# A change to a kernel

A Trainium2 kernel in Tile. Each change is traced through the code before it is run; then its result is given, and at the end why.

## The inputs

From the reference program:

~~~python
D_MODEL = 1024
BATCH = 1
SEQ = 2048
DEPTH = 1
ATTN_HEADS = 8
KV_HEADS = 2
Q_PER_KV = ATTN_HEADS // KV_HEADS
HEAD_DIM = 64
D_ATTN = ATTN_HEADS * HEAD_DIM
D_KV = KV_HEADS * HEAD_DIM
WINDOW = 128
BLOCK = 128
NUM_BUCKETS = 32
MAX_DISTANCE = 128
D_SSM = 512
SSM_GROUP = 16
N_SSM_GROUPS = D_SSM // SSM_GROUP
SSM_STATE = 64
N_DIRS = 2
N_BRANCHES = 2
EPS = 1e-6
NEG_INF = -1e30
D_IN = D_ATTN + 2 * D_KV + D_ATTN + 2 * D_SSM + N_BRANCHES * D_MODEL
SPLITS = (D_ATTN,
          D_ATTN + D_KV,
          D_ATTN + 2 * D_KV,
          2 * D_ATTN + 2 * D_KV,
          2 * D_ATTN + 2 * D_KV + D_SSM,
          2 * D_ATTN + 2 * D_KV + 2 * D_SSM)
kernel_name = "hybrid_gated_swa_s5_block"
_drawn_inputs = setup_inputs
def setup_inputs(seed: int = 0) -> dict:
    key = jax.random.key(seed)
    ks = jax.random.split(key, 24)
    nrm = lambda k, shape, scale: jax.random.normal(k, shape, jnp.float32) * scale
    L, G, P, C = DEPTH, N_SSM_GROUPS, SSM_STATE, SSM_GROUP
    a_im_init = math.pi * jnp.arange(P, dtype=jnp.float32)
    return {
        "x": nrm(ks[0], (BATCH, SEQ, D_MODEL), 1.0),
        "norm_gain": 1.0 + nrm(ks[1], (L, D_MODEL), 0.02),
        "w_in": nrm(ks[2], (L, D_MODEL, D_IN), D_MODEL ** -0.5),
        "b_gate": nrm(ks[3], (L, N_BRANCHES * D_MODEL), 0.02),
        "attn_sink": nrm(ks[4], (L, ATTN_HEADS), 0.5),
        "rel_bias_table": nrm(ks[5], (NUM_BUCKETS, ATTN_HEADS), 0.5),
        "ssm_a_re": -0.5 + nrm(ks[6], (L, N_DIRS, G, P), 0.01),
        "ssm_a_im": a_im_init + nrm(ks[7], (L, N_DIRS, G, P), 0.01),
        "ssm_log_dt": jax.random.uniform(ks[8], (L, N_DIRS, G), jnp.float32,
                                         math.log(1e-3), math.log(1e-1)),
        "ssm_b_re": nrm(ks[9], (L, N_DIRS, G, P, C), (2 * C) ** -0.5),
        "ssm_b_im": nrm(ks[10], (L, N_DIRS, G, P, C), (2 * C) ** -0.5),
        "ssm_c_re": nrm(ks[11], (L, N_DIRS, G, C, P), (2 * P) ** -0.5),
        "ssm_c_im": nrm(ks[12], (L, N_DIRS, G, C, P), (2 * P) ** -0.5),
        "ssm_d": nrm(ks[13], (L, D_SSM), 1.0),
        "w_glu": nrm(ks[14], (L, D_SSM, D_SSM), D_SSM ** -0.5),
        "b_glu": nrm(ks[15], (L, D_SSM), 0.02),
        "w_branch_attn": nrm(ks[16], (L, D_ATTN, D_MODEL), D_ATTN ** -0.5),
        "w_branch_ssm": nrm(ks[17], (L, D_SSM, D_MODEL), D_SSM ** -0.5),
        "w_out": nrm(ks[18], (L, D_MODEL, D_MODEL), D_MODEL ** -0.5),
        "final_norm_gain": 1.0 + nrm(ks[19], (D_MODEL,), 0.02),
    }
def setup_inputs(seed=0):
    import zlib
    import numpy as np
    out = dict(_drawn_inputs(seed))
    spreads = {}
    factors = {'norm_gain': 8.0,
     'b_gate': 21.74,
     'attn_sink': 8.0,
     'rel_bias_table': 3.25,
     'ssm_a_re': 64.0,
     'ssm_a_im': 46.2,
     'ssm_log_dt': 46.528,
     'ssm_b_re': 64.0,
     'ssm_b_im': 64.0,
     'ssm_c_re': 64.0,
     'ssm_c_im': 63.936,
     'b_glu': 40.097,
     'final_norm_gain': 8.044}
    for name, (base, spread) in spreads.items():
        noise = np.random.default_rng([zlib.crc32(name.encode()), seed]).standard_normal(out[name].shape)
        drawn = base * np.exp(spread * noise) if base else spread * noise
        out[name] = __import__('jax').numpy.asarray(drawn.astype(out[name].dtype))
    for name, factor in factors.items():
        out[name] = (out[name] * factor).astype(out[name].dtype)
    return out
~~~

## The kernel

This version passes the check below. Parts that the changes do not touch are left out, as marked.

~~~python
from contextlib import ExitStack
import concourse.bass as bass
import concourse.tile as tile
from concourse import mybir
from concourse._compat import with_exitstack
F32 = mybir.dt.float32
F32R = mybir.dt.float32r
I32 = mybir.dt.int32
BF16 = mybir.dt.bfloat16
AF = mybir.ActivationFunctionType
ALU = mybir.AluOpType
AX = mybir.AxisListType
PSUM = bass.MemoryType.PSUM
DRAM = bass.MemoryType.DRAM
S = 2048
D = 1024
KD = 8
BLK = 512
NBLK = 4
COL_Q, COL_K, COL_V, COL_ZA, COL_U, COL_ZS, COL_G = 0, 512, 640, 768, 1280, 1792, 2304
# ... lines 21 to 29 stand in the diff
SCAN_SLOT = 0.994
FIRST = 1.711
LAG = 3
@with_exitstack
def kernel_body(
    ctx: ExitStack,
    tc: tile.TileContext,
    x, norm_gain, w_in, b_gate, attn_sink, rel_bias_table, ssm_a_re, ssm_a_im,
# ... lines 38 to 42 left out
):
    nc = tc.nc
    V, A, Q, PE = nc.vector, nc.scalar, nc.gpsimd, nc.tensor
# ... lines 46 to 48 left out
    dram = ctx.enter_context(tc.tile_pool(name="dram", bufs=1, space=DRAM))
    def scratch(name, shape):
        if dbg and name in dbg:
            return dbg[name]
        return dram.tile(shape, F32, name=name)
    uS = scratch("uS", [512, T, M])
    yS = scratch("yS", [512, T, M])
    qS = scratch("qS", [512, S])
    kS = scratch("kS", [128, S])
    vS = scratch("vS", [S, 128])
# ... lines 59 to 64 left out
    zS = scratch("zS", [G // GB, 128, 15 * C])
    hS = scratch("hS", [2, 128, KD, BLK])
    const = ctx.enter_context(tc.tile_pool(name="const", bufs=1))
    wp = ctx.enter_context(tc.tile_pool(name="wp", bufs=1))
    h_pool = ctx.enter_context(ExitStack())
    stg = h_pool.enter_context(tc.tile_pool(name="stg", bufs=4))
    ps = ctx.enter_context(tc.tile_pool(name="ps", bufs=1, space=PSUM))
    PSB = {"pj": 3, "s1": 2, "s2": 2, "s3": 1}
# ... lines 73 to 75 left out
    def store(dst, src):
        stores.append((1, dst, src))
    def flush(all_=False):
        keep = []
        for n, d, s in stores:
            if n <= 0 or all_:
                A.dma_start(out=d, in_=s)
            else:
                keep.append((n - 1, d, s))
        stores[:] = keep
    HALF = "half"
    sides = []
    laters = []
    def later(n, f):
        laters.append((n, f))
    def tick():
        flush()
# ... lines 93 to 108 left out
    def add_side(gen, rate=1.0):
        sd = {"gen": gen, "rate": rate, "credit": 0.0, "done": False}
        sides.append(sd)
        return sd
# ... lines 113 to 118 left out
    def load_w(key, src, kt, cols, tag="raw", bufs=2):
        r = wp.tile([128, KD, 128], F32, tag=tag, name="raw", bufs=bufs)
        v = r.rearrange("p k c -> p (k c)")[:, 0:kt * cols].rearrange("p (k c) -> p k c", k=kt)
        nc.sync.dma_start(out=v, in_=src.rearrange("(k p) c -> p k c", p=128))
        wraw[key] = v
# ... lines 124 to 129 left out
    def split_w(key, kt, cols, tag="w", bufs=3, eng=Q):
# ... lines 131 to 143 left out
            r = wp.tile([128, KD, 128], F32, tag="raw", name="raw", bufs=2)
# ... lines 145 to 191 left out
    A.dma_start(out=ident, in_=c_ident)
# ... lines 193 to 195 left out
    A.dma_start(out=ngain, in_=norm_gain[0].rearrange("(k p) -> p k", p=128))
    hp = h_pool.enter_context(tc.tile_pool(name="hp", bufs=2))
    hblk = {}
    xt = {}
    def load_x(pool, b, tiles=range(4)):
# ... lines 201 to 206 left out
        A.activation(junk, xt[b, i], AF.Square, accum_out=ss[:, i:i + 1])
# ... lines 208 to 210 left out
    def make_h(pool, b):
        ss = pool.tile([128, 4], F32, tag="ss", name="ss", bufs=2)
        rs = pool.tile([128, 4], F32, tag="rs", name="rs", bufs=2)
        for i in range(4):
            square(pool, b, i, ss)
        yield
        stat(ss, rs, slice(0, 4))
        yield
        for i in range(4):
            V.tensor_scalar_mul(xt[b, i], xt[b, i], rs[:, i:i + 1])
        for _ in range(3):
            yield
        hh = hp.tile([128, KD, BLK], F32R, tag="hh", name="hh")
        hl = hp.tile([128, KD, BLK], F32R, tag="hl", name="hl")
        hblk[b] = (hh, hl)
        for k in range(KD):
            pt = bank("s1")
            for i in range(4):
                PE.transpose(pt[:, i * 128:(i + 1) * 128], xt[b, i][:, k * 128:(k + 1) * 128], ident)
            A.activation(hh[:, k], pt, AF.Copy, scale=ngain[:, k:k + 1])
            V.scalar_tensor_tensor(hl[:, k], pt, ngain[:, k:k + 1], hh[:, k].bitcast(F32), ALU.mult, ALU.subtract)
            yield
        for i in range(4):
            xt.pop((b, i))
    bg2 = const.tile([128, 16], F32, name="bg2")
    def load_bg2():
        A.dma_start(out=bg2, in_=b_gate[0].rearrange("(k p) -> p k", p=128))
# ... lines 238 to 242 left out
    def start(pool, keys, wsplit, wt):
# ... lines 244 to 256 left out
        hl = hp.tile([128, KD, BLK], F32R, tag="hl", name="hl")
# ... lines 258 to 301 left out
        evac(keys[0][0], keys[0][1], 0, pts[0])
# ... lines 303 to 309 left out
        evac(keys[1][0], keys[1][1], 0, pts[1])
        for i in range(4):
            xt.pop((0, i))
    def evac(kind, e, b, pt):
        tok = slice(b * BLK, (b + 1) * BLK)
        st = stg.tile([128, BLK], F32, tag="st", name="st")
        row = slice(e * 128, (e + 1) * 128)
        if kind == "u":
            sv = st.rearrange("p (j m) -> p j m", j=T)
            A.activation(sv, pt.rearrange("p (m j) -> p j m", j=T)[:, ::-1], AF.Copy)
            store(uS[row, :, b * 64:(b + 1) * 64], sv)
        elif kind == "k":
            A.activation(st, pt, AF.Copy)
            store(kS[:, tok], st)
        elif kind == "v":
            A.activation(st, pt, AF.Copy)
            def flip():
                p2 = bank("s2")
                for i in range(4):
                    PE.transpose(p2[:, i * 128:(i + 1) * 128], st[:, i * 128:(i + 1) * 128], ident)
                s2 = stg.tile([128, BLK], F32, tag="st", name="st")
                A.activation(s2, p2, AF.Copy)
                store(vS[tok, :].rearrange("(a p) c -> p a c", p=128), s2.rearrange("p (a c) -> p a c", a=4))
            later(2, flip)
        elif kind == "q":
            A.activation(st, pt, AF.Copy, scale=0.125)
            store(qS[row, tok], st)
        elif kind in ("za", "zs"):
# ... lines 338 to 340 left out
            store((zaS if kind == "za" else zsS)[row, tok], st)
        else:
            A.activation(st, pt, AF.Tanh, scale=0.5, bias=bg2[:, e:e + 1])
            store(gS[row, tok], st)
        tick()
    BASE = {"q": COL_Q, "k": COL_K, "v": COL_V, "za": COL_ZA, "u": COL_U, "zs": COL_ZS, "g": COL_G}
    def wcols(kind, e):
        c0 = BASE[kind] + e * 128
        return w_in[:, c0:c0 + 128]
    prm_pool = ctx.enter_context(ExitStack())
    prm = prm_pool.enter_context(tc.tile_pool(name="prm", bufs=1))
    wi_re = prm.tile([128, G, T], F32, name="wi_re")
    wi_im = prm.tile([128, G, T], F32, name="wi_im")
    wo_re = prm.tile([128, G, T], F32, name="wo_re")
    wo_im = prm.tile([128, G, T], F32, name="wo_im")
    NLEV = 8
    lv_re = prm.tile([128, G, NLEV], F32, name="lv_re")
    lv_sw = prm.tile([128, G, 2, NLEV], F32, name="lv_sw")
    bx_re = prm.tile([128, G + 1, C], F32, name="bx_re")
    bx_im = prm.tile([128, G + 1, C], F32, name="bx_im")
    bb_re, bb_im = bx_re[:, 0:G], bx_im[:, 0:G]
    cc_re = prm.tile([128, G, C], F32, name="cc_re")
# ... lines 363 to 368 stand in the diff
            n_[0] += 1
            return pool.tile(list(shape), dt, name=f"sm{n_[0]}")
        raw = sm((32, 3, 128))
        pw_re, pw_im = sm((128, G, T + 1)), sm((128, G, T + 1))
        for i, src in ((0, ssm_a_re), (1, ssm_a_im)):
            nc.sync.dma_start(out=raw[:, i].rearrange("g (d p) -> g d p", d=2), in_=src[0].rearrange("d g p -> g d p"))
        dt2 = sm((32, 2))
        nc.sync.dma_start(out=dt2, in_=ssm_log_dt[0].rearrange("d g -> g d"))
        for d in range(2):
            V.tensor_copy(raw[:, 2, d * 64:(d + 1) * 64], dt2[:, d:d + 1].to_broadcast([32, 64]))
        for src, dst in ((ssm_b_re, bb_re), (ssm_b_im, bb_im)):
# ... lines 380 to 382 left out
        for i, src in enumerate((ssm_c_re, ssm_c_im)):
# ... lines 384 to 390 left out
        Q.memset(dd, 0.0)
        for t in (bx_re, bx_im):
            Q.memset(t[:, G:], 0.0)
        for g in range(GB):
            nc.sync.dma_start(out=dd[g * 32:g * 32 + C], in_=ssm_d[0].rearrange("(i g c) -> g c i", g=GB, c=C)[g])
        yield 0.5
        pt = bank("s2")
        for i in range(3):
            PE.transpose(pt[:, i * 32:(i + 1) * 32], raw[:, i], ident[0:32, 0:32])
# ... lines 400 to 403 left out
        for i, dst in enumerate((cc_re, cc_im)):
            pt = bank("s2")
            for a in range(4):
                PE.transpose(pt[:, a * 128:(a + 1) * 128], craw[i][:, a], ident)
            A.activation(dst.rearrange("p g c -> p (g c)"), pt, AF.Copy)
# ... lines 409 to 412 left out
        def ts(o, a, s1, s2, o1, o2):
            if s2 is None:
                V.tensor_scalar(o, a, s1, None, o1)
            else:
                V.tensor_scalar(o, a, s1, s2, o1, o2)
# ... lines 418 to 422 left out
        def rnd(a, mul):
            o = ts(sm(), a, mul, MAGIC, ALU.mult, ALU.add)
            return ts(o, o, MAGIC, None, ALU.subtract, None)
# ... lines 426 to 495 left out
        tt(ci, ci, t2, ALU.subtract)
        tt(ci, ci, inv, ALU.mult)
        def cmul(or_, oi_, a, b):
# ... lines 499 to 504 left out
            tt(or_, t1, t2, ALU.subtract)
# ... lines 506 to 508 left out
        for i in range(2, T + 1):
            cmul(pw_re[:, :, i], pw_im[:, :, i], pw(i // 2), pw(i - i // 2))
        yield 8
        V.tensor_copy(lv_re[:, :, 0], pw_re[:, :, T])
        lv_im = lv_sw[:, :, 1]
        V.tensor_copy(lv_im[:, :, 0], pw_im[:, :, T])
# ... lines 515 to 518 left out
        f, b_ = slice(0, 64), slice(64, 128)
        for dst_i, dst_o, src in ((wi_re, wo_re, pw_re), (wi_im, wo_im, pw_im)):
            V.tensor_copy(dst_i[f], src[f, :, 0:T])
            V.tensor_copy(dst_i[b_], src[b_, :, T - 1::-1])
            V.tensor_copy(dst_o[f], src[f, :, 1:T + 1])
            V.tensor_copy(dst_o[b_], src[b_, :, T:0:-1])
        yield 8
        tb = [pool.tile([128, G, C], F32, tag=f"tb{i}", name=f"tb{i}") for i in range(4)]
        crb = cr.unsqueeze(2).to_broadcast([128, G, C])
        cib = ci.unsqueeze(2).to_broadcast([128, G, C])
        tt(tb[0], bb_re, crb, ALU.mult)
        tt(tb[1], bb_im, cib, ALU.mult)
        tt(tb[2], bb_re, cib, ALU.mult)
        tt(tb[3], bb_im, crb, ALU.mult)
# ... lines 533 to 560 stand in the diff
            wo = st[i]["wo"]
            A.activation(wo[1], wo[1], AF.Copy, scale=-1.0)
            ncc = pool.tile([128, GB, C], F32, tag="ncc", name="ncc", bufs=2)
            A.activation(ncc, cc_im[:, i * GB:(i + 1) * GB], AF.Copy, scale=-1.0)
# ... lines 565 to 587 stand in the diff
            g0 = i * GB
            s = st[i]
            wt = s["wt"]
            W = s["W"] = [pool.tile([128, 2, GB, 128], F32R, tag=t, name=t) for t in ("Wh", "Wl")]
            def low(n, pt):
                wh, wl = (t[:, n].rearrange("p g c -> p (g c)") for t in W)
                V.tensor_tensor(wl, pt, wh.bitcast(F32), ALU.subtract)
            last = None
            for n in range(2):
                pt = bank("s2")
                for g in range(GB):
                    PE.transpose(pt[:, g * 128:(g + 1) * 128], wt[n][:, g].rearrange("p j c -> p (j c)"), ident)
                if n == 1:
                    low(0, last)
                A.activation(W[0][:, n].rearrange("p g c -> p (g c)"), pt, AF.Copy)
                last = pt
                yield
            low(1, last)
        def zmat(i):
            g0 = i * GB
# ... lines 608 to 610 left out
            wo = s["wo"]
            Z = pool.tile([128, 15 * C], F32, tag="Z", name="Z")
            pf, pb = bank("s2"), bank("s2")
            def two(t, g):
                return t[:, g0 + g:g0 + g + 2].rearrange("p g c -> p (g c)")
            for d, pt, o0, c0 in ((f, pf, 16, 0), (b_, pb, 0, 16)):
                for n, bt in enumerate((bx_re, bx_im)):
                    for g in range(GB):
                        PE.matmul(
                            pt[g * 32:(g + 1) * 32, o0:o0 + 112], two(bt, g)[d],
                            wo[n][:, g].rearrange("p j c -> p (j c)")[d, c0:c0 + 112], start=n == 0, stop=n == 1,
                        )
                yield
            for n, (bt, ct) in enumerate(((bx_re, cc_re[:, g0:g0 + GB]), (bx_im, s["ncc"]))):
                for g in range(GB):
# ... lines 626 to 631 left out
            Mt = pool.tile([128, GB, 128], F32, tag="M", name="M")
            for g in range(GB):
                nc.sync.dma_start(
                    out=Mt[:, g],
                    in_=bass.AP(
                        tensor=zS.tensor, offset=zS.offset + (i * 128 + g * 32) * 15 * C,
                        ap=[[C, T], [15 * C, C], [1, 128]],
# ... lines 639 to 641 left out
        def inject(i):
            s = st[i]
            X = pool.tile([128, GB, 2, M + 2], F32, tag="X", name="X", bufs=2)
            s["X"] = X
            V.memset(X[:, :, :, 0:1], 0.0)
            for g in range(GB):
                pt = bank("s1").rearrange("p (r m) -> p r m", r=2)
                for n in range(2):
                    for m, (a, b) in enumerate(((0, 0), (0, 1), (1, 0))):
# ... lines 651 to 654 left out
        def scan(i):
            g0 = i * GB
            X = st[i]["X"]
            def fma(dst, src, lev, n):
                if n > 64:
                    for g in range(GB):
# ... lines 661 to 668 left out
                else:
                    sh = [128, GB, 2, n]
                    t = pool.tile([128, GB, 2, 64], F32, tag="ft", name="ft", bufs=1)[:, :, :, 0:n]
                    u = pool.tile([128, GB, 2, 64], F32, tag="fu", name="fu", bufs=1)[:, :, :, 0:n]
                    d, s_ = X[:, :, :, dst], X[:, :, :, src]
                    re = lv_re[:, g0:g0 + GB, lev:lev + 1].unsqueeze(2).to_broadcast(sh)
                    sw = lv_sw[:, g0:g0 + GB, :, lev:lev + 1].to_broadcast(sh)
# ... lines 676 to 679 left out
                    yield 0.25 + 4 * GB * 2 * n / 960.0
            TREE = 4
            for lev in range(TREE):
                s_ = 1 << lev
                n = M // (2 * s_)
                yield from fma(slice(2 * s_, M + 1, 2 * s_), slice(s_, M + 1 - s_, 2 * s_), lev, n)
            b = 1 << TREE
            for lev in range(TREE, NLEV):
                s_ = 1 << lev
                yield from fma(slice(b + s_, M + 1, b), slice(b, M + 1 - s_, b), lev, (M - s_) // b)
            for lev in range(TREE - 1, -1, -1):
                s_ = 1 << lev
                n = M // (2 * s_) - 1
                yield from fma(slice(3 * s_, M + 1, 2 * s_), slice(2 * s_, M + 1 - s_, 2 * s_), lev, n)
        def hcopy(i, half):
            X = st[i]["X"]
            gs = slice(half * 2, half * 2 + 2)
            st[i]["H"] = H = [pool.tile([128, 2, 2, M], F32R, tag=t, name=t) for t in ("Hh", "Hl")]
            for rows, xv in ((f, X[f, gs, :, 0:M]), (b_, X[b_, gs, :, M - 1::-1])):
                A.activation(H[0][rows], xv, AF.Copy)
            for rows, xv in ((f, X[f, gs, :, 0:M]), (b_, X[b_, gs, :, M - 1::-1])):
                V.tensor_tensor(H[1][rows], xv, H[0][rows].bitcast(F32), ALU.subtract)
        def emit(i, half):
            s = st[i]
            H = s["H"]
            pt = bank("s1")
            for j in range(2):
                g = half * 2 + j
                o = pt[:, j * M:(j + 1) * M]
                for m, (a, b) in enumerate(((0, 0), (0, 1), (1, 0))):
                    PE.matmul(o, s["M"][a][:, g], s["U"][half][b][:, j], start=m == 0, stop=False)
                for n in range(2):
                    for m, (a, b) in enumerate(((0, 0), (0, 1), (1, 0))):
                        w = s["ws"][n][a][:, g].rearrange("p j c -> p (j c)")
                        PE.matmul(o, w, H[b][:, j, n], start=False, stop=n == 1 and m == 2)
                if j == 0:
                    yield
            Y = stg.tile([128, BLK], F32, tag="st", name="Y")
            A.activation(Y, pt, AF.Copy)
            for j in range(2):
                store(chan(yS, i * GB + half * 2 + j), Y[:, j * M:(j + 1) * M])
# ... lines 721 to 735 stand in the diff
            def pieces():
                nx = i + 1 < NB
                if nx:
                    for _ in range(4 if i == 0 else 0):
                        yield
                    ms = mats(i + 1)
                    next(ms)
                    prep_o(i + 1)
                    yield
                if i > 0:
                    yield from emit(i - 1, 0)
                    hcopy(i - 1, 1)
                if nx:
                    yield from ms
                    split_u(i + 1, 0)
                    if i + 2 < NB:
                        prep_w(i + 2)
                if i > 0:
                    for _ in range(2 if nx else 3):
                        yield
# ... lines 756 to 761 stand in the diff
                    for _ in range(2 if i == 0 else 0):
                        yield
                    yield from inject(i + 1)
                    yield from zmat(i + 1)
            pc = pieces()
            left = SCAN_SLOT * FIRST
            for c_ in scan(i):
                left -= c_
                if left <= 0:
                    next(pc, None)
                    yield
                    left += SCAN_SLOT
            for _ in pc:
# ... lines 775 to 778 left out
        for half in range(2):
            yield from emit(NB - 1, half)
            if half == 0:
                hcopy(NB - 1, 1)
                yield
                yield
    def bias_vectors(pool):
# ... lines 786 to 789 left out
        A.dma_start(out=oh, in_=c_bucket)
        A.dma_start(out=mk, in_=c_mask)
        A.dma_start(out=tab, in_=rel_bias_table)
        def mm():
            pt = bank("s2")
# ... lines 795 to 798 left out
    def attention(pool, order):
# ... lines 800 to 802 left out
        A.dma_start(out=sk, in_=attn_sink.partition_broadcast(128))
        V.tensor_scalar(nsk, sk, -1.0, None, ALU.mult)
        A.dma_start(out=bias, in_=bass.AP(tensor=bS.tensor, offset=bS.offset, ap=[[1, 128], [512, 8], [1, 384]]))
        kst = pool.tile([128, 2, 2, S], F32R, tag="kst", name="kst", bufs=1)
        vst = pool.tile([128, S // 128, 2, 128], F32R, tag="vst", name="vst", bufs=1)
        kv = {}
        def kv_load(n):
            tok = slice(n * 512, (n + 1) * 512)
            r = pool.tile([128, 4, 384], F32, tag="p", name="kvr", bufs=2).rearrange("p h c -> p (h c)")
            kr = r[:, 0:1024].rearrange("p (h t) -> p h t", h=2)
            vr = r[:, 1024:1536].rearrange("p (a h c) -> p a h c", a=4, h=2)
            A.dma_start(out=kr[0:64], in_=kS[:, tok].rearrange("(h p) t -> p h t", p=64))
            A.dma_start(out=vr, in_=vS[tok].rearrange("(a p) (h c) -> p a h c", p=128, h=2))
            kv[n] = (kr, vr)
        kv_load(3)
# ... lines 818 to 824 stand in the diff
            vh = vst[:, n * 4:(n + 1) * 4, :, 0:64]
            A.activation(ka[0:64], kr[0:64], AF.Copy)
            V.tensor_copy(kb[64:128], kr[0:64])
            yield
            A.activation(vh, vr, AF.Copy)
            V.tensor_tensor(ka[64:128], kr[0:64], ka[0:64].bitcast(F32), ALU.subtract)
            V.tensor_tensor(kb[0:64], kr[0:64], ka[0:64].bitcast(F32), ALU.subtract)
# ... lines 832 to 844 stand in the diff
            st[u] = dict(qr=qr)
        def loadz(u):
            n, kv = u
            za = pool.tile([128, 2, 128], F32, tag="za", name="za", bufs=2)
            A.dma_start(
                out=za, in_=zaS[kv * 256:(kv + 1) * 256, n * 128:(n + 1) * 128].rearrange("(h p) t -> p h t", p=128)
            )
            st[u]["za"] = za
        def qsplit(u):
            s = st[u]
            qs = pool.tile([128, 4, 128], F32R, tag="qs", name="qs", bufs=2)
            A.activation(qs[0:64], s["qr"], AF.Copy)
            V.tensor_tensor(qs[64:128], s["qr"], qs[0:64].bitcast(F32), ALU.subtract)
            s["qs"] = qs
            n, kv = u
# ... lines 860 to 864 left out
        def scores(u, h):
            n, kv = u
# ... lines 867 to 872 left out
            pt = bank("s1")
            for r in range(2):
                PE.matmul(pt[:, 0:w], s["qs"][:, h], kst[:, r, kv, k0 * 128:k1 * 128], start=r == 0, stop=r == 1)
            V.tensor_tensor_reduce(
                out=p[:, h, 0:w], in0=pt[:, 0:w], in1=bias[:, kv * 4 + h, r0:r1:-1], scale=1.0, scalar=0.0,
                op0=ALU.add, op1=ALU.max, accum_out=mx[:, h:h + 1],
            )
        def soft(u, half):
            n, kv = u
            s = st[u]
            w, p = s["w"], s["p"]
            hs = slice(half * 2, half * 2 + 2)
            hh = slice(kv * 4 + half * 2, kv * 4 + half * 2 + 2)
# ... lines 886 to 888 left out
            for j in range(2):
                h = half * 2 + j
                A.activation(p[:, h, 0:w], p[:, h, 0:w], AF.Exp, bias=nm[:, j:j + 1], accum_out=den[:, j:j + 1])
            A.activation(es, es, AF.Exp)
        def norm(u, half):
            s = st[u]
            w, p = s["w"], s["p"]
            hs = slice(half * 2, half * 2 + 2)
# ... lines 897 to 899 left out
            for j in range(2):
                h = half * 2 + j
                V.tensor_scalar_mul(p[:, h, 0:w], p[:, h, 0:w], rec[:, j:j + 1])
        def trans(u, i):
# ... lines 904 to 906 left out
            pt = bank("s2")
# ... lines 908 to 911 left out
            A.activation(ph, pt, AF.Copy)
            s[i] = (ph, pl)
            return lambda: V.tensor_tensor(pl, pt, ph.bitcast(F32), ALU.subtract)
        def values(u, i):
            n, kv = u
# ... lines 917 to 922 left out
            for r, t in enumerate(s[i]):
                PE.matmul(
                    s["po"], vst[:, s["k"][0] + i, kv], t, start=i == 0 and r == 0, stop=i == nk - 1 and r == 1
                )
        def gather(u):
            po = st[u]["po"]
            st[u]["up"] = up = pool.tile([64, 4, 128], F32, tag="up", name="up", bufs=1)
            A.activation(up, po[64:128].rearrange("p (h t) -> p h t", h=4), AF.Copy)
        def result(u):
            n, kv = u
            s = st.pop(u)
# ... lines 934 to 939 left out
            late.append((aS[kv * 256:(kv + 1) * 256, n * 128:(n + 1) * 128].rearrange("(h p) t -> p h t", p=128), ob))
        def put():
            if late:
                d_, o_ = late.pop()
                A.dma_start(out=d_, in_=o_)
        while "q1" not in ready:
            yield
        NU = len(order)
        load(order[0])
        yield
        load(order[1])
        yield
        qsplit(order[0])
# ... lines 953 to 959 stand in the diff
                if u1 is not None and m in (2, 4, 5):
                    end = trans(u1, (2, 4, 5).index(m))
                if u0 is not None and m < 4:
                    scores(u0, m)
                if m == 5 and u1 is not None:
                    values(u1, 0)
                if m < 2 and u2 is not None:
                    values(u2, 1 + m)
                if m == 0 and u1 is not None:
                    norm(u1, 1)
                if m == 1:
                    nx = unit(i + 1)
                    if nx is not None:
                        qsplit(nx)
                if m == 2:
                    if u2 is not None:
# ... lines 976 to 981 stand in the diff
                        result(u2)
                    if u1 is not None:
                        loadz(u1)
                if m == 4 and u0 is not None:
                    soft(u0, 1)
                if m == 5:
                    if u0 is not None:
                        norm(u0, 0)
                    nx = unit(i + 2)
                    if nx is not None:
                        if nx[0] < 8:
                            while "q0" not in ready:
# ... lines 994 to 998 left out
    with tc.manual_schedule():
        s1 = ExitStack()
        rest = [(kk, e) for kk in ("q", "za", "zs") for e in range(4)]
        gates = [("g", e) for e in range(16)]
        BO = (2, 3, 1, 0)
        wo = {}
# ... lines 1005 to 1008 left out
        def h_split(b, k, r):
            if k == 0:
                hblk[b] = [hp.tile([128, KD, BLK], F32R, tag=t, name=t) for t in ("hh", "hl")]
            hh, hl = hblk[b]
            ks = slice(k, k + 2)
            A.activation(hh[:, ks], r, AF.Copy)
            for j in range(2):
                for c in range(2):
                    cs = slice(c * 256, (c + 1) * 256)
                    Q.tensor_tensor(hl[:, k + j, cs], r[:, j, cs], hh[:, k + j, cs].bitcast(F32), ALU.subtract)
        def wo_split(n, k, r, eng):
            if (0, n) not in wo:
                wo[0, n] = hp.tile([128, KD, BLK], F32R, tag="hh", name="woh")
                wo[1, n] = hp.tile([128, KD, BLK], F32R, tag="hl", name="wol")
            ks = slice(k, k + r.shape[1])
            A.activation(wo[0, n][:, ks], r, AF.Copy)
            if eng is V:
                V.tensor_tensor(wo[1, n][:, ks], r, wo[0, n][:, ks].bitcast(F32), ALU.subtract)
                return
            for j in range(r.shape[1]):
# ... lines 1029 to 1035 stand in the diff
            for k in range(0, KD, 2):
                witems.append(("h", b, k))
        for key in second:
            witems.append([wcols(*key)])
        wpos["glu"] = len(witems) + 2
        for b in BO:
            for e in (0, 2):
                if b == BO[0]:
                    witems.append(("wo", e))
                    witems.append(("wo", e + 4))
                witems.append([w_glu[0, :, (e + i) * 128:(e + i + 1) * 128] for i in range(2)])
            for e in range(KD):
# ... lines 1048 to 1056 stand in the diff
                wt[key] = split_w(key, KD, 128)
                return
            r = wraw.pop(key)
            th = wI.tile([128, KD, 128], F32R, name=f"wh{key[0]}{key[1]}")
            tl = wI.tile([128, KD, 128], F32R, name=f"wl{key[0]}{key[1]}")
            A.activation(th, r, AF.Copy)
            low_part(Q, tl, r, th)
            wt[key] = (th, tl)
        def spill(b, k):
            ks = slice(k, k + 2)
            t = hx.tile([128, 2, BLK], F32, tag="hx", name="hx", bufs=2)
            for j in range(2):
                for c in range(2):
                    cs = slice(c * 256, (c + 1) * 256)
                    hi, lo = (hblk[b][n][:, k + j, cs].bitcast(F32) for n in range(2))
                    Q.tensor_tensor(t[:, j, cs], hi, lo, ALU.add)
            store(hS[b, :, ks], t)
        load_x(xp, 0, (0, 1))
        load_w(wlist[0], wcols(*wlist[0]), KD, 128)
        load_x(xp, 0, (2, 3))
        load_w(wlist[1], wcols(*wlist[1]), KD, 128)
# ... lines 1078 to 1102 stand in the diff
                    next(sg)
                    wsplit1(wlist[1])
                    load_w(wlist[2], wcols(*wlist[2]), KD, 128)
                    load_x(xp, 1)
                    next(sg)
                    wsplit1(wlist[2])
                    load_w(wlist[3], wcols(*wlist[3]), KD, 128)
# ... lines 1110 to 1123 stand in the diff
                yield from ssm(sp)
            prm_pool.close()
            with tc.tile_pool(name="ap", bufs=1) as ap:
                yield from attention(ap, order)
            open_final()
            yield from gelu_prep(BO[0], 0)
            yield from attn_prep(BO[0], 0)
            load_zs(BO[0], 0)
# ... lines 1132 to 1134 left out
        def open_final():
            fp = fin["fp"] = ctx.enter_context(tc.tile_pool(name="fp", bufs=1))
# ... lines 1137 to 1141 left out
        def ftile(shape, dt, tag, name, bufs=1):
            return fin["fp"].tile(shape, dt, tag=tag, name=name, bufs=bufs)
        def gtile(name):
            return stg.tile([128, BLK], F32, tag="st", name=name)
# ... lines 1146 to 1148 left out
        def gelu_prep(b, lag):
# ... lines 1150 to 1152 left out
            def ld(e):
                t = ftile([128, D], F32, "xr", "yt", 3)
                y = t[:, 0:BLK].rearrange("p (j m) -> p j m", j=T)
                A.dma_start(out=y, in_=yS[e * 128:(e + 1) * 128, :, b * 64:(b + 1) * 64])
                ta = t[:, BLK:D]
                tl[e] = (y.rearrange("p j m -> p m j"), ta, ta.rearrange("p (m j) -> p m j", j=T))
# ... lines 1159 to 1167 left out
            def g3(e):
                yv, ta, tav = tl[e]
                V.scalar_tensor_tensor(tav, tav, 1.0, yv, ALU.add, ALU.mult)
                A.activation(gh[:, e], ta, AF.Copy)
            def g4(e):
                yv, ta, tav = tl.pop(e)
                V.tensor_tensor(gl[:, e], ta, gh[:, e].bitcast(F32), ALU.subtract)
# ... lines 1175 to 1180 left out
            for _ in range(1 + lag):
# ... lines 1182 to 1190 left out
        def attn_prep(b, lag):
            ax[b] = [ftile([128, 4, BLK], F32R, t, t) for t in ("ah", "al")]
            ah, al = ax[b]
            tok = slice(b * BLK, (b + 1) * BLK)
# ... lines 1195 to 1221 left out
        def glu(b):
            gh, gl = gx.pop(b)
            sx[b] = [ftile([128, 4, BLK], F32R, t, t) for t in ("sh", "sl")]
            sh, sl = sx[b]
# ... lines 1226 to 1292 left out
        def outp(b, last):
            mh, ml = mx.pop(b)
            for t in range(4):
# ... lines 1296 to 1299 left out
                for n in range(2):
                    pt = bank("s2")
                    cs = slice(n * 512, (n + 1) * 512)
                    for k in range(KD):
# ... lines 1304 to 1309 left out
                        elif k % 4 == 1:
# ... lines 1311 to 1318 left out
        def finish_half(xr, r0, n):
            cs = slice(n * BLK, (n + 1) * BLK)
# ... lines 1321 to 1330 left out
            Q.tensor_tensor(sm[:, 2:3], sm[:, 2:3], mhalf[:, 0:1], ALU.pow)
            V.tensor_scalar_mul(xf[:, 0:BLK], xf[:, 0:BLK], sm[:, 2:3])
            nc.sync.dma_start(out=out[r0:r0 + 128, 0:BLK], in_=xf[:, 0:BLK])
            A.activation(xf[:, BLK:D], xf[:, BLK:D], AF.Copy, scale=sm[:, 2:3])
            A.dma_start(out=out[r0:r0 + 128, BLK:D], in_=xf[:, BLK:D])
        def finish(xr, r0):
# ... lines 1337 to 1340 left out
            def f2():
                V.tensor_scalar(sm[:, 1:2], sm[:, 0:1], 1.0 / D, 1e-6, ALU.mult, ALU.add)
                Q.tensor_tensor(sm[:, 1:2], sm[:, 1:2], mhalf[:, 0:1], ALU.pow)
# ... lines 1344 to 1351 left out
        sd = add_side(chain(), RATE2)
        for key in first:
            w = wnext()
            for b in (2, 3):
                proj(key[0], key[1], b, w)
            if key == rest[-1]:
                flush(True)
                ready.add("q1")
        ws = [wnext(1 if n + 1 < len(shared) else 0) for n in range(len(shared))]
        wpos["lag"] = 0
        for b in (2, 3, 0, 1):
            for n, (key, w) in enumerate(zip(shared, ws)):
                for _ in range((2, 1, 1)[n] if b in (3, 0) else b == 1 and n == 1):
                    wsplit_next()
                proj(key[0], key[1], b, w)
        wpos["lag"] = WLAG
        sd["rate"] = RATE3
        for key in second[:-3]:
# ... lines 1370 to 1375 stand in the diff
        wpos["lag"] = 0
        ws = [wnext(1), wnext(1), wnext(0)]
        for b in (0, 1):
            for n, (key, w) in enumerate(zip(second[-3:], ws)):
                for _ in range(2 if b == 1 else 0):
                    wsplit_next()
                proj(key[0], key[1], b, w)
        drain(sd)
        flush(True)
        glu(BO[0])
        for i, b in enumerate(BO):
            nxt = BO[i + 1] if i + 1 < NBLK else None
            if nxt is not None:
                sg = add_side(gelu_prep(nxt, 1), 1.0)
# ... lines 1390 to 1393 left out
            if nxt is not None:
                glu(nxt)
                sa = add_side(attn_prep(nxt, 1), 1.0)
# ... lines 1397 to 1399 left out
        while laters:
# ... lines 1401 to 1419 left out
def kernel(**inputs):
# ... lines 1421 to 1423 left out
    from concourse import mybir as _mybir
    from concourse.bass_utils import run_bass_kernel_spmd as _run
    nc = _bacc.Bacc("TRN2", target_bir_lowering=False, num_devices=1)
    arrays, args = {}, []
    for name, a in [(n, _np.ascontiguousarray(inputs[n])) for n in _INS] + _consts():
        arrays[f"in_{name}_dram"] = a
        args.append(nc.dram_tensor(f"in_{name}_dram", a.shape, _mybir.dt.from_np(a.dtype), kind="ExternalInput").ap())
    for i, (shape, dtype) in enumerate(_OUTS):
        dt = _mybir.dt.from_np(_np.dtype(dtype))
        args.append(nc.dram_tensor(f"out_{i}_dram", shape, dt, kind="ExternalOutput").ap())
# ... lines 1434 to 1438 left out
~~~

## The check

Each version is built for the chip and then run in the instruction-level simulator with its race detector on. The run must end, and the outputs must be finite and agree with the reference within bounds. A version can fail by a data race, a semaphore race, a deadlock, NaN or inf, wrong values, a read of memory that it has not written, or a refusal by the build. The simulator fills memory that was never written with NaN and refuses most reads of bytes that still belong to an earlier tile. Tile gives a tile its slot at its first write; tiles of one tag take their slots in the order in which the code first writes them, while other ready work may be reordered; a deadlock over slots is found when the kernel is built.

## Change 1, to the kernel above

~~~diff
--- before.py
+++ after.py
@@ -21,9 +21,9 @@
 G, P, C, T = 32, 64, 16, 8
 M = S // T
 GB = 4
-RATE1 = 1.336
-RATE2 = 1.237
-RATE3 = 1.499
+RATE1 = 1.75
+RATE2 = 1.13
+RATE3 = 1.45
 WLAG = 2
 WOP = 1
 GELU_Q = 0.044715 ** 0.5
@@ -363,6 +363,25 @@
     cc_im = prm.tile([128, G, C], F32, name="cc_im")
     dd = prm.tile([128, G // GB], F32, name="dd")
     eye = prm.tile([128, C], F32, name="eye")
+    tabs = prm_pool.enter_context(tc.tile_pool(name="tabs", bufs=1))
+    st_ssm = {}
+    sh = [128, GB, T, C]
+    def bc(t, i, wide):
+        return t[:, i * GB:(i + 1) * GB].unsqueeze(3 if wide else 2).to_broadcast(sh)
+    def table(i, tag, p_re, p_im, q_re, q_im, bufs):
+        o = [tabs.tile(sh, F32, tag=f"{tag}{n}", name=f"{tag}{n}", bufs=bufs) for n in range(2)]
+        pr, pi, qr, qi = bc(p_re, i, 1), bc(p_im, i, 1), bc(q_re, i, 0), bc(q_im, i, 0)
+        for n, (a, b, c, d, op) in enumerate(((pr, qr, pi, qi, ALU.subtract), (pr, qi, pi, qr, ALU.add))):
+            for g in range(GB):
+                tmp = [tabs.tile([128, T, C], F32, tag=f"t{m}", name=f"t{m}") for m in range(2)]
+                Q.tensor_tensor(tmp[0], a[:, g], b[:, g], ALU.mult)
+                Q.tensor_tensor(tmp[1], c[:, g], d[:, g], ALU.mult)
+                Q.tensor_tensor(o[n][:, g], tmp[0], tmp[1], op)
+        return o
+    def prep_w(i):
+        st_ssm[i] = {"wt": table(i, "wt", wi_re, wi_im, bb_re, bb_im, 1)}
+    def prep_o(i):
+        st_ssm[i]["wo"] = table(i, "wo", wo_re, wo_im, cc_re, cc_im, 2)
     def ssm_params(pool):
         n_ = [0]
         def sm(shape=(128, G), dt=F32):
@@ -533,28 +552,13 @@
         tt(bb_re, tb[0], tb[1], ALU.subtract)
         tt(bb_im, tb[2], tb[3], ALU.add)
         yield 4
+        prep_w(0)
+        prep_o(0)
     def ssm(pool):
         f, b_ = slice(0, 64), slice(64, 128)
-        st = {}
+        st = st_ssm
         raw_u = {}
         NB = G // GB
-        sh = [128, GB, T, C]
-        def bc(t, i, wide):
-            return t[:, i * GB:(i + 1) * GB].unsqueeze(3 if wide else 2).to_broadcast(sh)
-        def table(i, tag, p_re, p_im, q_re, q_im, bufs):
-            o = [pool.tile(sh, F32, tag=f"{tag}{n}", name=f"{tag}{n}", bufs=bufs) for n in range(2)]
-            pr, pi, qr, qi = bc(p_re, i, 1), bc(p_im, i, 1), bc(q_re, i, 0), bc(q_im, i, 0)
-            for n, (a, b, c, d, op) in enumerate(((pr, qr, pi, qi, ALU.subtract), (pr, qi, pi, qr, ALU.add))):
-                for g in range(GB):
-                    tmp = [pool.tile([128, T, C], F32, tag=f"t{m}", name=f"t{m}") for m in range(2)]
-                    Q.tensor_tensor(tmp[0], a[:, g], b[:, g], ALU.mult)
-                    Q.tensor_tensor(tmp[1], c[:, g], d[:, g], ALU.mult)
-                    Q.tensor_tensor(o[n][:, g], tmp[0], tmp[1], op)
-            return o
-        def prep_w(i):
-            st[i] = {"wt": table(i, "wt", wi_re, wi_im, bb_re, bb_im, 1)}
-        def prep_o(i):
-            st[i]["wo"] = table(i, "wo", wo_re, wo_im, cc_re, cc_im, 2)
         def split_o(i):
             st[i]["ws"] = [split(t, sh, f"ws{n}", 1) for n, t in enumerate(st[i].pop("wo"))]
         def sign_o(i):
@@ -565,23 +569,23 @@
             st[i]["ncc"] = ncc
         def chan(t, g):
             return bass.AP(tensor=t.tensor, offset=t.offset + g * C * T * M, ap=[[M, T], [T * M, C], [1, M]])
-        def load_u(i, half):
-            U = pool.tile([128, 2, M], F32, tag="u", name="u")
-            for j in range(2):
-                nc.sync.dma_start(out=U[:, j], in_=chan(uS, i * GB + half * 2 + j))
-            raw_u[i, half] = U
-        def split(raw, shape, tag, bufs):
-            hi, lo = [pool.tile(shape, F32R, tag=tag + t, name=tag + t, bufs=bufs) for t in "hl"]
+        def load_u(i):
+            raw_u[i] = []
+            for half in range(2):
+                lo = pool.tile([128, 2, M], F32R, tag=f"U{half}l", name=f"U{half}l", bufs=2)
+                raw = lo.bitcast(F32)
+                for j in range(2):
+                    nc.sync.dma_start(out=raw[:, j], in_=chan(uS, i * GB + half * 2 + j))
+                raw_u[i].append((lo, raw))
+        def parts(hi, lo, raw):
             A.activation(hi, raw, AF.Copy)
             V.tensor_tensor(lo, raw, hi.bitcast(F32), ALU.subtract)
             return hi, lo
+        def split(raw, shape, tag, bufs):
+            return parts(*(pool.tile(shape, F32R, tag=tag + t, name=tag + t, bufs=bufs) for t in "hl"), raw)
         def split_u(i, half):
-            u = raw_u.pop((i, half))
-            st[i].setdefault("U", []).append(split(u, [128, 2, M], f"U{half}", 2))
-            if half == 0:
-                load_u(i, 1)
-            elif i + 1 < NB:
-                load_u(i + 1, 0)
+            hi = pool.tile([128, 2, M], F32R, tag=f"U{half}h", name=f"U{half}h", bufs=2)
+            st[i].setdefault("U", []).append(parts(hi, *raw_u[i][half]))
         def split_m(i):
             st[i]["M"] = split(st[i].pop("m"), [128, GB, 128], "M", 1)
         def mats(i):
@@ -721,15 +725,14 @@
             yield
             if half == 1:
                 st.pop(i)
-        prep_w(0)
-        load_u(0, 0)
-        prep_o(0)
-        for _ in range(7):
+        load_u(0)
+        for _ in range(3):
             yield
         split_u(0, 0)
         split_u(0, 1)
         yield from mats(0)
         prep_w(1)
+        load_u(1)
         yield from inject(0)
         yield from zmat(0)
         for i in range(NB):
@@ -756,6 +759,8 @@
                     yield from emit(i - 1, 1)
                 if nx:
                     split_u(i + 1, 1)
+                if 1 < i + 2 < NB:
+                    load_u(i + 2)
                 split_m(i)
                 split_o(i)
                 if nx:
@@ -818,7 +823,7 @@
         kv_load(2)
         for _ in range(4):
             yield
-        for n in range(3, -1, -1):
+        for n in (3, 2):
             tok = slice(n * 512, (n + 1) * 512)
             kr, vr = kv.pop(n)
             ka, kb = kst[:, 0, :, tok], kst[:, 1, :, tok]
@@ -832,13 +837,32 @@
             V.tensor_tensor(vst[:, n * 4:(n + 1) * 4, :, 64:128], vr, vh.bitcast(F32), ALU.subtract)
             yield
             yield
-            if n >= 2:
-                kv_load(n - 2)
+        def kv_late():
+            def part():
+                return pool.tile([128, 4, 128], F32, tag="qr", name="kvp", bufs=2)
+            for n in (1, 0):
+                for c in range(2):
+                    tok = slice(n * 512 + c * 256, n * 512 + c * 256 + 256)
+                    ka, kb = kst[:, 0, :, tok], kst[:, 1, :, tok]
+                    kr = part()[0:64].rearrange("p a t -> p (a t)").rearrange("p (h t) -> p h t", h=2)
+                    A.dma_start(out=kr, in_=kS[:, tok].rearrange("(h p) t -> p h t", p=64))
+                    yield
+                    A.activation(ka[0:64], kr, AF.Copy)
+                    V.tensor_copy(kb[64:128], kr)
+                    V.tensor_tensor(ka[64:128], kr, ka[0:64].bitcast(F32), ALU.subtract)
+                    V.tensor_tensor(kb[0:64], kr, ka[0:64].bitcast(F32), ALU.subtract)
+                tok = slice(n * 512, (n + 1) * 512)
+                vr = part().rearrange("p a (h c) -> p a h c", h=2)
+                A.dma_start(out=vr, in_=vS[tok].rearrange("(a p) (h c) -> p a h c", p=128, h=2))
+                yield
+                vh = vst[:, n * 4:(n + 1) * 4, :, 0:64]
+                A.activation(vh, vr, AF.Copy)
+                V.tensor_tensor(vst[:, n * 4:(n + 1) * 4, :, 64:128], vr, vh.bitcast(F32), ALU.subtract)
         st = {}
         late = []
         def load(u):
             n, kv = u
-            qr = pool.tile([64, 4, 128], F32, tag="qr", name="qr", bufs=2)
+            qr = pool.tile([128, 4, 128], F32, tag="qr", name="qr", bufs=2)[0:64]
             A.dma_start(
                 out=qr, in_=qS[kv * 256:(kv + 1) * 256, n * 128:(n + 1) * 128].rearrange("(h p) t -> p h t", p=64)
             )
@@ -953,7 +977,11 @@
         yield
         def unit(i):
             return order[i] if 0 <= i < NU else None
+        kl = kv_late()
         for i in range(NU + 3):
+            if i == 5:
+                while "kv0" not in ready:
+                    yield
             u0, u1, u2 = unit(i), unit(i - 1), unit(i - 2)
             for m in range(6):
                 end = None
@@ -976,6 +1004,8 @@
                         gather(u2)
                     if u0 is not None:
                         soft(u0, 0)
+                if m == 2 and i >= 5:
+                    next(kl, None)
                 if m == 3:
                     put()
                     if u2 is not None:
@@ -1029,7 +1059,8 @@
                 for c in range(2):
                     cs = slice(c * 256, (c + 1) * 256)
                     Q.tensor_tensor(wo[1, n][:, k + j, cs], r[:, j, cs], wo[0, n][:, k + j, cs].bitcast(F32), ALU.subtract)
-        first, shared, second = rest + gates[:13], gates[13:], rest + gates[:13]
+        keys = [("k", 0), ("v", 0)]
+        first, shared, second = keys + rest + gates[:13], gates[13:], keys + rest + gates[:13]
         for key in first + shared:
             witems.append([wcols(*key)])
         for b in range(2):
@@ -1048,9 +1079,9 @@
                 witems.append([w[0, :, e * 128:(e + 1) * 128] for w in (w_branch_attn, w_branch_ssm)])
         xp = s1.enter_context(tc.tile_pool(name="xp", bufs=1))
         wI = s1.enter_context(tc.tile_pool(name="wI", bufs=1))
-        s2 = ExitStack()
-        hx = s2.enter_context(tc.tile_pool(name="hx", bufs=1))
-        wlist = [("u", 0), ("u", 1), ("u", 2), ("u", 3), ("k", 0), ("v", 0)]
+        hx = s1.enter_context(tc.tile_pool(name="hx", bufs=1))
+        spool = s1.enter_context(tc.tile_pool(name="spool", bufs=1))
+        wlist = [("u", 0), ("u", 1), ("u", 2), ("u", 3)]
         wt = {}
         def wsplit1(key):
             if len(wt) < 3:
@@ -1078,25 +1109,20 @@
         for b in range(NBLK):
             gen = None
             for i, key in enumerate(wlist):
-                if b == 0 and 0 < i <= 3:
-                    wsplit1(wlist[i + 2])
-                    if i + 3 < len(wlist):
-                        load_w(wlist[i + 3], wcols(*wlist[i + 3]), KD, 128)
-                if i == 1 and b + 1 < NBLK:
-                    gen = add_side(make_h(xp, b + 1), RATE1)
+                if b == 0 and i == 1:
+                    wsplit1(wlist[3])
+                if i == (b == 0) and b + 1 < NBLK:
+                    gen = add_side(make_h(xp, b + 1), RATE1 * (1 + (b == 0)))
                     if b + 2 < NBLK:
                         load_x(xp, b + 2)
-                if b == 2 and i == 3:
-                    s2.close()
-                    spool = s1.enter_context(tc.tile_pool(name="spool", bufs=1))
+                if b == 0 and i == 2:
                     bias_vectors(spool)
                     params = ssm_params(spool)
                     next(params)
                 if b == 1 and i == 0:
                     load_bg2()
-                if b == NBLK - 1 and i == 0:
-                    pr = add_side(params, 1.0)
-                if b == NBLK - 1 and i == 2:
+                    pr = add_side(params, 0.4)
+                if b == NBLK - 1 and i == 1:
                     wpre()
                 if b == 0 and i == 0:
                     sg = start(xp, wlist[0:2], wsplit1, wt)
@@ -1110,14 +1136,17 @@
                     next(sg, None)
                 elif b > 0 or i > 1:
                     proj(key[0], key[1], b, wt[key])
-                if b < 2 and 1 < i:
-                    spill(b, 2 * (i - 2))
+                if b == 0 and i > 1:
+                    spill(0, 4 * (i - 2))
+                    spill(0, 4 * (i - 2) + 2)
+                elif b == 1:
+                    spill(1, 2 * i)
             if gen is not None:
                 drain(gen)
         drain(pr)
         flush(True)
         s1.close()
-        order = [(n, kv) for n in list(range(8, 16)) + list(range(7, -1, -1)) for kv in range(2)]
+        order = [(n, kv) for n in list(range(9, 16)) + list(range(8, -1, -1)) for kv in range(2)]
         ready = set()
         def chain():
             with tc.tile_pool(name="sp", bufs=1) as sp:
@@ -1370,6 +1399,9 @@
             w = wnext()
             for b in (0, 1):
                 proj(key[0], key[1], b, w)
+            if key == rest[0]:
+                flush(True)
+                ready.add("kv0")
             if key == rest[7]:
                 flush(True)
                 ready.add("q0")
~~~

### Trace

1. The hunks, in order.
 - Rates: `RATE1`, `RATE2` and `RATE3` change how many side steps fall between projections.
 - Tables: `table`, `prep_w`, `prep_o` move to pool `tabs` (tags wt, wo, t0, t1). `st` becomes `st_ssm`.
 - `ssm_params`: now ends with `prep_w(0)` and `prep_o(0)`.
 - `load_u(i)`: DMAs straight into `U0l`/`U1l` (bufs=2). The "u" tile is gone and the split is in place.
 - `ssm`: three initial yields, `load_u(1)` after `mats(0)`, `load_u(i + 2)` in `pieces`.
 - Attention: only n=3,2 are loaded first. `kv_late` uses tag "qr", which grows to 128 partitions. There is a wait on "kv0" at i=5.
 - Keys: k and v leave `wlist` for `first` and `second`.
 - Phase 1: `hx` and `spool` are open together. Spills, params and make_h move. `order` starts at 9.

2. Tables. `tabs` is entered into `prm_pool`, which closes after `sp` closes and before `attention`. `prep_w(0)` reads `wi_*` and `bb_*`; both are written before the last `yield 4`. `drain(pr)` finishes the generator before `ssm` starts. `wt` has one buffer: `prep_w(1)` follows `mats(0)`, its last reader. `wo` has two: wo(0) is read by `split_o(0)` in pieces(0) and wo(2) is written in pieces(1). These close.

3. In-place split. The DMA writes `lo.bitcast(F32)`, A reads it for `hi`, then V writes `lo` from `raw` minus `hi` at the same addresses. The Trainium skill gives `tensor_tensor` no 2-port mode, so the overlap hazard it describes for that mode does not arise. The matmuls read `lo` after V's write. All bytes of [128, 2, 256] are covered by j=0,1.

4. U slots. U(0) and U(1) fill both slots. pieces(0) calls `load_u(2)`, but U(0) is still read by `emit(0, 0)` and `emit(0, 1)` in pieces(1). Does this loop? The sync DMA for U0l(2) waits for emit(0,0), and that for U1l(2) waits for emit(0,1). `split_u(2, 0)` stands after emit(0,0), and `split_u(2, 1)` after emit(0,1), so the direct chain is acyclic. At i=3 the same holds: load_u(5) waits on emit(3), which stands in pieces(4) before its split. The last load is i=5, U(7).

5. The sync queue behind that wait. `load_w` and the `Mt` DMAs also use sync. `Mt(1)`, queued after `load_u(2)`, is read by `split_m(1)`, which follows emit(0,1), so it closes. Weight loads queued behind it reach A through `split_w`, and A also runs `hcopy(0, 1)`, which emit(0,1) needs. A split of a blocked weight placed ahead of that hcopy would close a cycle. The raw tag has two buffers and `WLAG` is 2, so a weight is split at most about two keys, or four projections, after its load is issued. From load_u(2) to hcopy(0,1) there are about twelve side steps. If a projection gives around three slots, at rate 1.13 that is about 3.6 projections. The margin is small, and the loops in `proj` and `wnext` are left out. No printed line closes the cycle, and none excludes it.

6. V flips beside ssm. `flip` takes an "s2" bank, and ssm now holds s2 banks. `mats` keeps one across a yield and leaves the other free. `zmat` keeps pf and pb across yields, so a flip there would put PE transposes ahead of the matmuls that complete them. The v evacuations are projections 3 and 4, so flips fall near projections 4 and 5, side steps about 8 and 10. zmat(0) holds pf and pb near steps 11 to 13 and zmat(1) near 27 to 29. These are estimates, since the stepping lines are left out. They fall clear of both.

7. Spills. For b=0, i=2 gives k=0,2 and i=3 gives k=4,6; b=1 gives 0,2,4,6. All of `hS[0]` and `hS[1]` is written. `hx` has two buffers, so the third spill at b=0, i=3 waits for the first store. Q therefore waits on an A DMA. Could A be stuck first? A would block on hh for b=2, since hh(0) is read by the blocked spills. `make_h(2)` is added at b=1, i=0, and its first hh write is its sixth step: square, stat, multiply, then the rest of three yields. At 1.75 the first projection gives about four steps, so the store precedes the hh write.

8. Late K and V. Unit i=14 is n=8, the first to need block 7. `next(kl)` starts at i=5: the calls at 5, 6, 7 load both K parts and V of n=1, and the call at 8 finishes its splits. The calls through 11 finish n=0. Everything is written well before unit 14. Earlier units, n=9 to 15, touch blocks 8 to 15, written from kv 2 and 3.

9. The "qr" tag. At m=2, unit i+1 has been split at m=1, so at most one kvp is live. The load at m=5 takes the second slot and is consumed at m=1 of i+1. Then the old kvp is consumed before the next is written. Two slots suffice. `kr` is [64, 2, 256] on partitions 0 to 63, and `vr` is [128, 4, 2, 64], both matching their DRAM views.

10. Stores before reads. The first `kv_load(3)` and `kv_load(2)` follow the whole of ssm, more than a hundred steps, while k and v for b=2,3 are projections 1 to 4. For b=0,1, "kv0" is set after `rest[0]` with `flush(True)`. The v b=1 flip has had at least two further ticks by then, and the V load of n=1 comes two units later. The spin at i=5 ends, because projections proceed without attention.

11. Space. Phase 1 gains about 13 KiB of `tabs` and overlaps `hx` (8 KiB) with `spool`. `wI` drops from three keys to one, saving 16 KiB. Later, tables leave `sp` and the kvr reload goes. The phase 1 total cannot be formed, as the x and spool tiles are left out.

12. Weighing. Data coverage, shapes and late K/V order all hold. The riskiest accesses are the early `load_u(i + 2)` blocking sync and the third spill waiting for a store; both have acyclic direct chains, and the first rests on tuned step counts. If something fails, a deadlock is the likeliest. The printed lines lean towards a pass, through emit(i,1) standing before `split_u(i + 2, 1)`.

Verdict before the run: it passes the check (chance of passing: 60 in 100).

### Result

The version deadlocked.

~~~text
DeadlockException: Deadlock detected!
Tile U0l_2071 (needed by I-2072, InstDMACopy from kernel.py::578) is waiting for a slot of tag 'U0l' (without tag= or offset=, a tile's tag is its name) of pool 'sp' (bufs=2); all of that tag's slots are held by U0l_1484, U0l_1618.
If the tiles on a line above must be live at the same time, raise bufs= for their tag or give some of them another tag.
  line 1466, in kernel: with _tile.TileContext(nc) as tc:
~~~

## Why change 1 failed

Another version passed the same check. Against the failing version:

~~~diff
--- before.py
+++ after.py
@@ -569,23 +569,23 @@
             st[i]["ncc"] = ncc
         def chan(t, g):
             return bass.AP(tensor=t.tensor, offset=t.offset + g * C * T * M, ap=[[M, T], [T * M, C], [1, M]])
-        def load_u(i):
-            raw_u[i] = []
-            for half in range(2):
-                lo = pool.tile([128, 2, M], F32R, tag=f"U{half}l", name=f"U{half}l", bufs=2)
-                raw = lo.bitcast(F32)
-                for j in range(2):
-                    nc.sync.dma_start(out=raw[:, j], in_=chan(uS, i * GB + half * 2 + j))
-                raw_u[i].append((lo, raw))
-        def parts(hi, lo, raw):
+        def load_u(i, half):
+            U = pool.tile([128, 2, M], F32, tag="u", name="u")
+            for j in range(2):
+                nc.sync.dma_start(out=U[:, j], in_=chan(uS, i * GB + half * 2 + j))
+            raw_u[i, half] = U
+        def split(raw, shape, tag, bufs):
+            hi, lo = [pool.tile(shape, F32R, tag=tag + t, name=tag + t, bufs=bufs) for t in "hl"]
             A.activation(hi, raw, AF.Copy)
             V.tensor_tensor(lo, raw, hi.bitcast(F32), ALU.subtract)
             return hi, lo
-        def split(raw, shape, tag, bufs):
-            return parts(*(pool.tile(shape, F32R, tag=tag + t, name=tag + t, bufs=bufs) for t in "hl"), raw)
         def split_u(i, half):
-            hi = pool.tile([128, 2, M], F32R, tag=f"U{half}h", name=f"U{half}h", bufs=2)
-            st[i].setdefault("U", []).append(parts(hi, *raw_u[i][half]))
+            u = raw_u.pop((i, half))
+            st[i].setdefault("U", []).append(split(u, [128, 2, M], f"U{half}", 2))
+            if half == 0:
+                load_u(i, 1)
+            elif i + 1 < NB:
+                load_u(i + 1, 0)
         def split_m(i):
             st[i]["M"] = split(st[i].pop("m"), [128, GB, 128], "M", 1)
         def mats(i):
@@ -725,14 +725,13 @@
             yield
             if half == 1:
                 st.pop(i)
-        load_u(0)
+        load_u(0, 0)
         for _ in range(3):
             yield
         split_u(0, 0)
+        yield from mats(0)
         split_u(0, 1)
-        yield from mats(0)
         prep_w(1)
-        load_u(1)
         yield from inject(0)
         yield from zmat(0)
         for i in range(NB):
@@ -759,8 +758,6 @@
                     yield from emit(i - 1, 1)
                 if nx:
                     split_u(i + 1, 1)
-                if 1 < i + 2 < NB:
-                    load_u(i + 2)
                 split_m(i)
                 split_o(i)
                 if nx:
~~~

In `pieces()` with i = 0, the added `load_u(i + 2)` makes the first writes of `U0l` and `U1l` for index 2. Each tag has `bufs=2`, and indices 0 and 1 hold both slots: likely U0l_1484 and U0l_1618, with U0l_2071 as index 2.

U(0) is released only after `emit(0, 0)`, whose matmuls read `s["U"][half]`. That emit is written in `pieces()` with i = 1, after `inject(1)`, `zmat(1)` and the rest of `scan(0)`. The `nc.sync` DMA I-2072 therefore waits for work that stands later in the code, and every later sync DMA queues behind it.

The message does not print the rest of the cycle. Likely a weight load behind I-2072 feeds a weight split on A, or a projection on PE, ordered before `hcopy(0, 0)` or `emit(0, 0)`.

The rule comes from the message: a tile waits while all slots of its tag are held.

All three hunks cure this. Raw input again has its own tag `u`. `load_u(i + 1, 0)` follows `split_u(i, 1)`, the previous user of that slot, so the DMA waits only on a split already written. The `U0l` slot is then claimed by V in `split_u(2, 0)`, after `emit(0, 0)`. The calls `load_u(1)` and `load_u(i + 2)` are gone.

On a chip. The build stops while the instructions are being ordered, so no program exists and nothing reaches a chip.

The trace in hindsight. Step 4 found the right wait, "The sync DMA for U0l(2) waits for emit(0,0)", but closed only the direct chain as acyclic. Step 5 carried it to the sync queue and the likely cycle, then let a guessed margin stand: "about twelve side steps", "about 3.6 projections" (12 / (3 × 1.13) is 3.5). The first loop runs two projections per key, so this is about 1.8 keys, only about half a projection short of the two keys of lag it assumed, which is less than the error of such an estimate. Step 12 then leaned on "acyclic direct chains", although step 5 had shown that the direct chain was not the one at risk.

Step 12 did name this access among its two riskiest and a deadlock as the likeliest failure. The printed order was enough to weigh it more heavily: the earlier code claimed `U0l` only at the split, after the emit, while the change moves that claim ahead of it onto the queue shared with `load_w`.

Step 7's third `spill` also waits on a store. Those lines are unchanged in the passing version, which passed, so that was no fault. It also shows that a wait on a store is not by itself the deadlock; the work queued behind a wait matters.

To carry over. When a change lets a prefetch DMA write straight into a double-buffered tile, check whether the slot's last reader is written after the DMA. If it is, follow everything queued behind that DMA, weight loads included, and do not close the case on estimated step counts.
